# A change to a kernel

A Trainium2 kernel in Tile for eight cores. Each change is traced through the code before it is run; then its result is given, and at the end why.

## The inputs

From the reference program:

~~~python
D_MODEL = 1024
BATCH = 1
SEQ = 1024
DEPTH = 1
D_SSM = 1024
D_ATTN = 1024
D_MIX = D_SSM + D_ATTN
SSM_HEAD_DIM = 64
SSM_HEADS = D_SSM // SSM_HEAD_DIM
SSM_GROUPS = 2
SSM_HPG = SSM_HEADS // SSM_GROUPS
D_STATE = 128
D_CONV = 5
CHUNK = 128
CONV_CH = D_SSM + 2 * SSM_GROUPS * D_STATE
ATTN_HEAD_DIM = 64
ATTN_HEADS = D_ATTN // ATTN_HEAD_DIM
KV_HEADS = 4
Q_PER_KV = ATTN_HEADS // KV_HEADS
WINDOW = 128
BLK = 128
NUM_BUCKETS = 32
MAX_DISTANCE = 128
MAX_EXACT = 8
EPS = 1e-6
NEG_INF = -1e30
PROJ_SIZES = [
    D_SSM,
    CONV_CH,
    2 * SSM_HEADS,
    ATTN_HEADS * ATTN_HEAD_DIM,
    KV_HEADS * ATTN_HEAD_DIM,
    KV_HEADS * ATTN_HEAD_DIM,
    D_ATTN,
]
D_PROJ = int(sum(PROJ_SIZES))
PROJ_SPLITS = [int(s) for s in np.cumsum(PROJ_SIZES)[:-1]]
kernel_name = "hymba_ssd_swa_bidir_layer"
_drawn_inputs = setup_float32
def setup_float32(seed: int = 0) -> dict:
    key = jax.random.key(0)
    ks = jax.random.split(key, 16)
    f32 = jnp.float32
    x = jax.random.normal(ks[0], (BATCH, SEQ, D_MODEL), f32)
    norm_in_g = 1.0 + 0.02 * jax.random.normal(ks[1], (D_MODEL,), f32)
    w_in = jax.random.normal(ks[2], (D_MODEL, D_PROJ), f32) * D_MODEL ** -0.5
    conv_w = jax.random.normal(ks[3], (D_CONV, CONV_CH), f32) * D_CONV ** -0.5
    conv_b = 0.02 * jax.random.normal(ks[4], (CONV_CH,), f32)
    dt0 = jnp.exp(jax.random.uniform(ks[5], (2, SSM_HEADS), f32,
                                     math.log(1e-3), math.log(1e-1)))
    dt_bias = dt0 + jnp.log(-jnp.expm1(-dt0))
    a_log = jnp.log(jax.random.uniform(ks[6], (2, SSM_HEADS), f32, 1.0, 16.0))
    d_skip = 1.0 + 0.1 * jax.random.normal(ks[7], (SSM_HEADS,), f32)
    ssd_norm_g = 1.0 + 0.02 * jax.random.normal(ks[8], (D_SSM,), f32)
    rel_bias = 0.1 * jax.random.normal(ks[9], (NUM_BUCKETS, ATTN_HEADS), f32)
    sink = 0.5 * jax.random.normal(ks[10], (ATTN_HEADS,), f32)
    attn_norm_g = 1.0 + 0.02 * jax.random.normal(ks[11], (D_ATTN,), f32)
    w_out = jax.random.normal(ks[12], (DEPTH, D_MIX, D_MODEL), f32) * D_MIX ** -0.5
    final_norm_g = 1.0 + 0.02 * jax.random.normal(ks[13], (D_MODEL,), f32)
    return {"x": x, "norm_in_g": norm_in_g, "w_in": w_in, "conv_w": conv_w,
            "conv_b": conv_b, "dt_bias": dt_bias, "a_log": a_log, "d_skip": d_skip,
            "ssd_norm_g": ssd_norm_g, "rel_bias": rel_bias, "sink": sink,
            "attn_norm_g": attn_norm_g, "w_out": w_out, "final_norm_g": final_norm_g}
def setup_float32(seed=0):
    import zlib
    import numpy as np
    out = dict(_drawn_inputs(seed))
    spreads = {}
    factors = {'conv_b': 3.514,
     'ssd_norm_g': 6.181,
     'sink': 8.0,
     'attn_norm_g': 5.653,
     'final_norm_g': 2.738}
    for name, (base, spread) in spreads.items():
        noise = np.random.default_rng([zlib.crc32(name.encode()), seed]).standard_normal(out[name].shape)
        drawn = base * np.exp(spread * noise) if base else spread * noise
        out[name] = __import__('jax').numpy.asarray(drawn.astype(out[name].dtype))
    for name, factor in factors.items():
        out[name] = (out[name] * factor).astype(out[name].dtype)
    return out
def setup_inputs():
    return {k: jnp.asarray(v).astype(jnp.bfloat16) for k, v in setup_float32(0).items()}
~~~

## The kernel

This version passes the check below. Lines that stand in the diff are not repeated here, as marked.

~~~python
import math
import numpy as np
import ml_dtypes
from concourse import mybir
import concourse.bass as bass
from concourse.replica_groups import get_cc_xor_peer_info
BF = mybir.dt.bfloat16
F32 = mybir.dt.float32
ACT = mybir.ActivationFunctionType
ALU = mybir.AluOpType
AX = mybir.AxisListType
ET = mybir.EngineType
GROUPS = [list(range(8))]
EPS = 1e-6
_dbg = None
def dump(name, ap):
    if _dbg is not None:
        _dbg(name, ap)
def input_shard_spec():
    return {"x": (None, ("core_a", "core_b", "hbm"), None)}
def _consts():
    t = np.arange(128)
    eye = np.eye(128)
    ule = (t[:, None] <= t[None, :]).astype(np.float32)
    uge = (t[:, None] >= t[None, :]).astype(np.float32)
    sgt = (t[:, None] > t[None, :]).astype(np.float32)
    slt = (t[:, None] < t[None, :]).astype(np.float32)
    ones = np.ones((128, 128), np.float32)
    j = np.arange(512)
    rel = j - 255
    half = 16
    n = np.abs(rel)
    nf = np.maximum(n, 1).astype(np.float32)
    large = 8 + (np.log(nf / np.float32(8)) / np.float32(math.log(16.0)) * np.float32(8)).astype(np.int32)
    large = np.minimum(large, half - 1)
    bucket = (rel > 0).astype(np.int32) * half + np.where(n < 8, n, large)
    oh = np.zeros((128, 512), np.float32)
    inw = n <= 128
    oh[bucket[inw], j[inw]] = 1.0
# ... lines 40 to 59 stand in the diff
    w_out = ins["w_out"]
    def peer(logical, node, x):
        q = get_cc_xor_peer_info(logical, x, node_id_4=node)
        return dict(pid=q.peer_pid, routing_id=q.peer_routing_id, dma_engine_mask=q.peer_dma_mask)
    def ndma(logical, node, x):
        return bin(peer(logical, node, x)["dma_engine_mask"]).count("1")
# ... lines 66 to 85 stand in the diff
            return ps.tile(list(shape), dt, name=name, tag="A", bufs=6)
        def pt(name, shape=(128, 1024), dt=BF):
            return ps.tile(list(shape), dt, name=name, tag="T", bufs=2)
        def evac(out_ap, in_ap, eng):
            if eng == "V":
                V.tensor_copy(out=out_ap, in_=in_ap)
            else:
                S.activation(out_ap, in_ap, ACT.Copy)
        def after(inst, dep, why):
            tc.add_manual_dep(inst.ins, dep.ins.name,
                              mybir.DependencyInfo(mybir.DependencyClass.Sync, mybir.DependencyReason.DATA), reason=why)
        chain = []
        def big(eng, **kw):
            d = eng.dma_start(**kw)
            if len(chain) >= 4:
                after(d, chain[-4], "load window")
            chain.append(d)
            return d
        def wload(name, c0, n):
            t = st([128, 8, n], BF, name)
            for hh in range(4):
                big(nc.sync, out=t[:, hh * 2:(hh + 1) * 2, :],
                    in_=w_in[hh * 256:(hh + 1) * 256, c0:c0 + n].rearrange("(k p) c -> p k c", p=128))
            return t
        cst = st([128, 768], BF, "cst")
        oht = st([33, 512], BF, "oht")
        rb = st([33, 16], BF, "rb")
        cwr = st([6, 1536], BF, "cwr")
        cbr = st([1, 1024], BF, "cbr")
        gro = st([1, 1024], BF, "gro")
        gsm = st([16, 128], BF, "gsm")
        small = st([128, 96], BF, "small")
        cst32 = st([128, 4], F32, "cst32")
        P.memset(cst32[:, 0:1], EPS)
        P.memset(cst32[:, 1:2], 1.0)
        P.memset(cst32[:, 2:3], 4.0 * EPS)
        P.memset(cst32[:, 3:4], -0.5)
        NHALF = cst32[:, 3:4]
        P.memset(rb[:], 1.0)
        one_r = st([1, 128], BF, "one_r")
        P.memset(one_r[:], 1.0)
        EPSC = cst32[:, 0:1]
        ONE32 = cst32[:, 1:2]
        X1 = st([128, 1024], BF, "x1")
        nc.sync.dma_start(out=X1[:], in_=x[0, :, :])
        nc.scalar.dma_start(out=gro[:], in_=ins["norm_in_g"][:].unsqueeze(0))
        nc.sync.dma_start(out=cst[:], in_=cst_d[:, 0:768])
# ... lines 133 to 140 stand in the diff
        SGT = cst[:, 384:512]
        SLT = cst[:, 512:640]
# ... lines 143 to 157 stand in the diff
        nc.sync.dma_start(out=gsm[8:16, :], in_=ins["attn_norm_g"][:].rearrange("(k p) -> k p", p=128))
        Wxs.append(wload("Wxs1", 1536, 512))
# ... lines 160 to 165 stand in the diff
            S.activation(dst, ss, ACT.Ln, scale=1.0 / n, bias=EPSC)
            S.activation(dst, dst, ACT.Exp, scale=-0.5)
        junk = st([128, 1024], BF, "junk")
        def normed(src, n, tag):
            ss = st([n, 1], F32, "ss" + tag)
            rs = st([n, 1], F32, "rs" + tag)
            S.activation(junk[0:n, :], src[:], ACT.Square, accum_out=ss[:])
            S.activation(rs[:], ss[:], ACT.Ln, scale=1.0 / 1024, bias=EPSC[0:n])
            S.activation(rs[:], rs[:], ACT.Exp, scale=-0.5)
            return rs
        gin = st([128, 1024], BF, "gin")
        gbs = []
        for i in range(2):
            gb = pa("gb")
            T.matmul(gb[:], one_r[:], gro[:, i * 512:(i + 1) * 512], start=True, stop=True)
            gbs.append(gb)
        for i in range(2):
            evac(gin[:, i * 512:(i + 1) * 512], gbs[i][:], "V")
        rs1 = normed(X1, 128, "1")
        xn1 = st([128, 1024], BF, "xn1")
        V.tensor_tensor(out=xn1[:], in0=X1[:], in1=gin[:], op=ALU.mult)
        cps = pa("cps", (128, 72))
        for t in range(12):
            T.matmul(cps[:, t * 6:(t + 1) * 6], cwr[:, t * 128:(t + 1) * 128], cst[0:6, 0:6], start=True, stop=True)
        cw = st([128, 12, 6], F32, "cw")
        V.tensor_copy(out=cw[:].rearrange("p a b -> p (a b)"), in_=cps[:])
        V.tensor_scalar(out=xn1[:], in0=xn1[:], scalar1=rs1[:], scalar2=None, op0=ALU.mult)
        warm = pa("warm")
        for i in range(3):
            T.matmul(warm[:], I, cst[:, 0:512], start=True, stop=True)
        dg = st([128, 12, 5, 128], BF, "dg")
        def diag(t, eng):
            if eng == "P":
                P.tensor_tensor(out=dg[:, t, :, :], in0=I.unsqueeze(1).to_broadcast([128, 5, 128]),
                                in1=cw[:, t, 0:5].unsqueeze(2).to_broadcast([128, 5, 128]), op=ALU.mult)
                return
            for k in range(5):
                if eng == "V":
                    V.tensor_scalar(out=dg[:, t, k, :], in0=I, scalar1=cw[:, t, k:k + 1], scalar2=None, op0=ALU.mult)
                else:
# ... lines 206 to 213 stand in the diff
        xrecv, krecv, recv = cc.sems
        ring_send(cc, xrecv, (xh[0:2, :], X1[126:128, :]), (xh[2:4, :], X1[0:2, :]))
        ring_wait(cc, xrecv, [xh[:]])
        for t in (10, 11):
            diag(t, "P")
        tp1 = pt("tpx1")
        for k in range(8):
# ... lines 221 to 228 stand in the diff
            for k in range(8):
                T.matmul(kp[:, hf * 128:(hf + 1) * 128], Wkv[:, k, hf * 128:(hf + 1) * 128], hT[:, k, OWN], start=(k == 0), stop=(k == 7))
        evac(kvs[:, 0:256], kp[:], "S")
        vp = pa("vp", (128, 256))
# ... lines 233 to 249 stand in the diff
        tphv = tph[:].rearrange("p (k s) -> p k s", k=8)
        evac(hT[:, :, 0:2], tphv[:, :, 0:2], "V")
        evac(hT[:, :, 130:132], tphv[:, :, 2:4], "V")
        u = st([128, 32], F32, "u")
        V.tensor_tensor(out=u[:], in0=dps[:], in1=small[:, 0:32], op=ALU.add)
        nu = st([128, 32], F32, "nu")
        V.scalar_tensor_tensor(out=nu[:], in0=u[:], scalar=-1.0, in1=u[:], op0=ALU.mult, op1=ALU.min)
        eu = st([128, 32], F32, "eu")
        S.activation(eu[:], nu[:], ACT.Exp)
        lu = st([128, 32], F32, "lu")
        S.activation(lu[:], eu[:], ACT.Ln, bias=ONE32)
        diag(4, "S")
        diag(8, "V")
        dt = st([128, 32], F32, "dt")
# ... lines 264 to 269 stand in the diff
            n = len(tiles)
            for i, t in enumerate(tiles):
                for k in range(8):
                    T.matmul(pp[:, i * 132:(i + 1) * 132], wt[:, k, c0 + i * 128:c0 + (i + 1) * 128], hT[:, k, HAL],
                             start=(k == 0), stop=(k == 7))
            evac(xpre[:, tiles[0]:tiles[0] + n, :].rearrange("p a b -> p (a b)"), pp[:, 0:n * 132], eng)
        bc = st([128, 4, 128], BF, "bc")
        def conv_bc(i):
            pc = pa("pc", (128, 128))
            for k in range(5):
                T.matmul(pc[:], dg[:, 8 + i, k, :], xpre[:, 8 + i, k:k + 128], start=(k == 0), stop=(k == 4))
            S.activation(bc[:, i, :], pc[:], ACT.Silu, bias=cw[:, 8 + i, 5:6])
        xs = st([128, 1024], BF, "xs")
        def conv_xs(hf):
            pc = pa("pcx")
            T.matmul(pc[:], ONES[0:1, :], cbr[:, hf * 512:(hf + 1) * 512], start=True, stop=False)
            for t in range(4):
                for k in range(5):
                    T.matmul(pc[:, t * 128:(t + 1) * 128], xpre[:, hf * 4 + t, k:k + 128], dg[:, hf * 4 + t, k, :],
                             start=False, stop=(k == 4 and t == 3))
            S.activation(xs[:, hf * 512:(hf + 1) * 512], pc[:], ACT.Silu)
        proj_pre([8, 9], Wbc, 0, "V")
        diag(9, "V")
        proj_pre([10, 11], Wbc, 256, "V")
        cps2 = pa("cps2", (128, 96))
        T.matmul(cps2[:, 0:16], ULE, a[:, 0:16], start=True, stop=True)
        T.matmul(cps2[:, 16:32], UGE, a[:, 16:32], start=True, stop=True)
        T.matmul(cps2[:, 32:64], ONES, a[:], start=True, stop=True)
        T.matmul(cps2[:, 64:80], SGT, a[:, 0:16], start=True, stop=True)
        T.matmul(cps2[:, 80:96], SLT, a[:, 16:32], start=True, stop=True)
        ecs = st([128, 96], F32, "ecs")
        S.activation(ecs[:], cps2[:], ACT.Exp)
        S.preload_act_table_set("silu_and_others")
        wd = st([128, 32], F32, "wd")
        V.tensor_tensor(out=wd[:], in0=dt[:], in1=ecs[:, 64:96], op=ALU.mult)
        for t in (5, 6, 7):
            diag(t, "V")
        af = st([128, 16, 128], BF, "af")
        ab = st([128, 16, 128], BF, "ab")
        def bc128(o, c, m, q, eng):
# ... lines 310 to 324 stand in the diff
        proj_pre([3], Wxs[0], 384, "S")
        conv_xs(0)
        cbp = pa("cbp", (128, 256))
        for g in range(2):
            T.matmul(cbp[:, g * 128:(g + 1) * 128], bc[:, g, :], bc[:, 2 + g, :], start=True, stop=True)
        gps = pa("gps", (128, 16))
        T.matmul(gps[:], gsm[:], cst[0:16, 0:16], start=True, stop=True)
        gcol = st([128, 16], F32, "gcol")
# ... lines 333 to 341 stand in the diff
        cbb = st([128, 2, 128], BF, "cbb")
        cbv = cbp[:].rearrange("p (g l) -> p g l", g=2)
# ... lines 344 to 350 stand in the diff
            big(nc.sync, out=biasT[:, hh * 4:(hh + 1) * 4, 0:384], in_=bass.AP(vd, hh * 4 * 512, [[1, 128], [512, 4], [1, 384]]))
        Wz = [wload(f"Wz{i}", 512 * i, 512) for i in range(2)]
        Wga = [wload(f"Wga{i}", 4128 + 512 * i, 512) for i in range(2)]
        xs3 = xs[:].rearrange("p (h d) -> p h d", h=16)
        Xf = st([128, 16, 64], BF, "Xf")
        Xb = st([128, 16, 64], BF, "Xb")
        xsD = st([128, 16, 64], BF, "xsD")
        Xfd = st([128, 16, 64], BF, "Xfd")
        Xbd = st([128, 16, 64], BF, "Xbd")
        def xmul(o, w, c, g, eng):
            hs = slice(g * 8, (g + 1) * 8)
            eng.tensor_tensor(out=o[:, hs, :], in0=xs3[:, hs, :],
                              in1=w[:, c + g * 8:c + (g + 1) * 8].unsqueeze(2).to_broadcast([128, 8, 64]), op=ALU.mult)
        def state(g):
            for di, Xd in ((0, Xfd), (1, Xbd)):
                sp = pa("sp")
                T.matmul(sp[:], Bsn[:, g, :], Xd[:, g * 8:(g + 1) * 8, :].rearrange("p a b -> p (a b)"), start=True, stop=True)
                evac(snd[:, g * 4:(g + 1) * 4, di * 128:(di + 1) * 128], sp[:].rearrange("p (d f) -> p d f", d=4), "VS"[di])
        xmul(Xfd, wd, 0, 0, V)
        xmul(Xbd, wd, 16, 0, V)
        proj_pre([4, 5, 6], Wxs[1], 0, "V")
        proj_pre([7], Wxs[1], 384, "S")
        state(0)
        conv_xs(1)
        zs = st([128, 1024], BF, "zs")
# ... lines 376 to 389 stand in the diff
        rdec = st([128, 8, 4], F32, "rdec")
        P.tensor_tensor(out=rdec[:, :, 0:2], in0=rcv[:, :, 256:258], in1=rcv[:, :, 260:262], op=ALU.add)
        P.tensor_tensor(out=rdec[:, ::-1, 2:4], in0=rcv[:, :, 258:260], in1=rcv[:, :, 262:264], op=ALU.add)
        S.preload_act_table_set("exp_and_others")
        E = st([128, 16, 128], BF, "E")
        def e_block(q):
            gp = pa("gp")
            T.matmul(gp[:], SGT, af[:, q * 4:(q + 1) * 4, :].rearrange("p a b -> p (a b)"), start=True, stop=False)
            T.matmul(gp[:], SLT, ab[:, q * 4:(q + 1) * 4, :].rearrange("p a b -> p (a b)"), start=False, stop=True)
            S.activation(E[:, q * 4:(q + 1) * 4, :].rearrange("p a b -> p (a b)"), gp[:], ACT.Exp)
        Sf = st([128, 16, 128], BF, "Sf")
        Sb = st([128, 16, 128], BF, "Sb")
        def s_mul(g):
            hs = slice(g * 8, (g + 1) * 8)
            V.tensor_tensor(out=Sf[:, hs, :], in0=E[:, hs, :], in1=cbf[:, g, :].unsqueeze(1).to_broadcast([128, 8, 128]), op=ALU.mult)
            V.tensor_tensor(out=Sb[:, hs, :], in0=E[:, hs, :], in1=cbb[:, g, :].unsqueeze(1).to_broadcast([128, 8, 128]), op=ALU.mult)
        snd2 = st([128, 8, 256], BF, "snd2")
        car = st([128, 8, 4, 64], F32, "car")
        P.memset(car[:, 0], 0.0)
        rfl = rcv[:]
        for stp in range(7):
            cf, cb_ = stp, 7 - stp
            inc_ = bass.AP(rfl.tensor, rfl.offset + cf * 264, [list(rfl.ap[0]), [(cb_ - cf) * 264 + 128, 2], [1, 128]])
            nxt = car[:, stp + 1].rearrange("p (r h) d -> p r (h d)", r=2)
            if stp == 0:
                P.tensor_copy(out=nxt, in_=inc_)
                continue
            P.tensor_tensor(out=car[:, stp + 1], in0=car[:, stp], in1=rdec[:, stp, :].unsqueeze(2).to_broadcast([128, 4, 64]), op=ALU.mult)
            P.tensor_tensor(out=nxt, in0=nxt, in1=inc_, op=ALU.add)
        for b, src in ((1, kvs[:, 0:256]), (0, knb[:, 0, 0:256]), (2, knb[:, 1, 0:256])):
            sv = src.rearrange("p (h s) -> p h s", h=2)
# ... lines 421 to 441 stand in the diff
        sss = st([128, 2], F32, "sss")
        rs_ = st([128, 2], F32, "rs_")
        def y_diag(g):
            yps[g] = yp = pa("yp")
# ... lines 446 to 467 stand in the diff
            t = st([128, 4, 1024], BF, f"Wo{i}")
            r0 = i * 512
            for hh in range(4):
                big(nc.sync, out=t[:, hh:hh + 1, :], in_=w_out[0, r0 + hh * 128:r0 + (hh + 1) * 128, :].rearrange("(k p) c -> p k c", p=128))
            Wo.append(t)
        gfin = st([128, 1024], BF, "gfin")
        nc.sync.dma_start(out=gfin[:], in_=ins["final_norm_g"][:].partition_broadcast(128))
        nsk = st([128, 16], F32, "nsk")
        V.tensor_scalar(out=nsk[:], in0=small[:, 80:96], scalar1=-1.0, scalar2=None, op0=ALU.mult)
        for hh in range(2):
            hs = slice(hh * 8, (hh + 1) * 8)
            V.tensor_scalar(out=biasT[:, hs, 0:128], in0=biasT[:, hs, 0:128], scalar1=edge[:, 1:2], scalar2=None, op0=ALU.add)
            V.tensor_scalar(out=biasT[:, hs, 256:384], in0=biasT[:, hs, 256:384], scalar1=edge[:, 0:1], scalar2=None, op0=ALU.add)
        nm = st([128, 16], F32, "nm")
        den = st([128, 16], F32, "den")
        oat = st([128, 16, 64], BF, "oat")
        heads = [(hf, j, aa) for hf in range(2) for j in range(4) for aa in range(2)]
        SP, LG, PB, PT_, OP = {}, {}, {}, {}, {}
        def hid(i):
            hf, j, aa = heads[i]
            return hf * 8 + aa * 4 + j
        def a_scores(i):
            hf, j, aa = heads[i]
            h = hid(i)
            SP[i] = pa("sps", (128, 384))
            T.matmul(SP[i][:].rearrange("p (b s) -> p b s", b=3), qT[:, hf * 4 + (j % 2) * 2 + j // 2, :], kpad[:, :, hf * 2 + aa, :],
                     start=True, stop=True)
            LG[i] = sb.tile([128, 384], F32, name="lg", tag="lg", bufs=3)
            V.tensor_tensor_reduce(out=LG[i][:], in0=SP[i][:], in1=biasT[:, h, ::-1], scale=1.0, scalar=nsk[:, h:h + 1],
                                   op0=ALU.add, op1=ALU.min, accum_out=nm[:, h:h + 1])
        rd = st([128, 16], F32, "rd")
        def a_exp(i):
            h = hid(i)
            PB[i] = sb.tile([128, 384], BF, name="pb", tag="pb", bufs=4)
            S.activation(PB[i][:], LG[i][:], ACT.Exp, bias=nm[:, h:h + 1], scale=-1.0, accum_out=den[:, h:h + 1])
            if i % 8 == 7:
                hs = slice(hid(i) // 8 * 8, hid(i) // 8 * 8 + 8)
                es = st([128, 8], F32, f"es{i // 8}")
                V.tensor_tensor(out=es[:], in0=nm[:, hs], in1=nsk[:, hs], op=ALU.subtract)
                S.activation(es[:], es[:], ACT.Exp)
                V.tensor_tensor(out=es[:], in0=es[:], in1=den[:, hs], op=ALU.add)
                V.reciprocal(out=rd[:, hs], in_=es[:])
        def a_tr(i):
            tpp = pt("tpp", (128, 384))
            for b in range(3):
                T.transpose(tpp[:, b * 128:(b + 1) * 128], PB[i][:, b * 128:(b + 1) * 128], I)
            PT_[i] = sb.tile([128, 384], BF, name="pT", tag="pT", bufs=4)
            evac(PT_[i][:], tpp[:], "VSV"[i % 3])
        def a_pv(i):
            hf, j, aa = heads[i]
            h = hid(i)
            if i % 8 == 0:
                OP[hf] = pa("op_")
            kv = hf * 2 + aa
            for b in range(3):
                T.matmul(OP[hf][:, (h % 8) * 64:(h % 8 + 1) * 64], PT_[i][:, b * 128:(b + 1) * 128], vvb[b][:, kv * 64:(kv + 1) * 64],
                         start=(b == 0), stop=(b == 2))
            if i % 8 == 7:
                hs = slice(hf * 8, (hf + 1) * 8)
                V.tensor_tensor(out=oat[:, hs, :], in0=OP[hf][:].rearrange("p (h d) -> p h d", h=8),
                                in1=rd[:, hs].unsqueeze(2).to_broadcast([128, 8, 64]), op=ALU.mult)
        def y_off(g):
# ... lines 530 to 545 stand in the diff
        GP, TH = {}, {}
        def g_mm(i, ks):
            W = (Wz + Wga)[i]
            if ks == 0:
                GP[i] = pa("gap")
            for k in range(ks * 4, ks * 4 + 4):
                T.matmul(GP[i][:], hT[:, k, OWN], W[:, k, :], start=(k == 0), stop=(k == 7))
        def g_silu2(i):
            TH[i] = st([128, 512], F32, f"th{i % 2}")
            S.activation(TH[i][:], GP[i][:], ACT.Tanh, scale=0.5)
            dst = (zs, gas)[i // 2]
            V.scalar_tensor_tensor(out=dst[:, i % 2 * 512:(i % 2 + 1) * 512], in0=TH[i][:], scalar=1.0, in1=GP[i][:], op0=ALU.add, op1=ALU.mult)
        def a_gate(hf):
            sl = slice(hf * 512, (hf + 1) * 512)
            V.tensor_tensor(out=ya[:, sl], in0=ya[:, sl], in1=gas[:, sl], op=ALU.mult)
            S.activation(junk[:, sl], ya[:, sl], ACT.Square, accum_out=ssa[:, hf:hf + 1])
        def y_gate(g):
            sl = slice(g * 512, (g + 1) * 512)
            S.activation(junk[:, sl], ys[:, sl], ACT.Square, accum_out=sss[:, g:g + 1])
# ... lines 565 to 618 stand in the diff
            if L1 <= i < 16 + L1:
                a_exp(i - L1)
            if L2 <= i < 16 + L2:
                a_tr(i - L2)
            if i >= L3:
                a_pv(i - L3)
                if i - L3 == 15:
                    a_gate(1)
            if i == 16:
# ... lines 628 to 667 stand in the diff
            nc.sync.dma_start(out=outr[:, :, 0, :], in_=mine[:].rearrange("p (c f) -> p c f", c=4))
            for c in range(4):
                for arm in tc.SwitchCoreId([ET.Pool], n=256):
                    if arm.logical % 8 == 0:
                        total = sum(ndma(arm.logical ^ k, arm.node_id_4, k) for k in range(1, 8))
                        cc.wait_inc(sems[c], total, acquire=[every[:, c]])
                nc.sync.dma_start(out=outr[:, c, 1:8, :], in_=every[:, c, 1:8, :])
~~~

## The check

Each version is built for the chip and then run in the instruction-level simulator with its race detector on. The run must end, and the outputs must be finite and agree with the reference within bounds. A version can fail by a data race, a semaphore race, a deadlock, NaN or inf, wrong values, a read of memory that it has not written, or a refusal by the build. The simulator fills memory that was never written with NaN and refuses most reads of bytes that still belong to an earlier tile. Tile gives a tile its slot at its first write; tiles of one tag take their slots in the order in which the code first writes them, while other ready work may be reordered; a deadlock over slots is found when the kernel is built.

## Change 1, to the kernel above

~~~diff
--- before.py
+++ after.py
@@ -40,20 +40,11 @@
     oh[32, ~inw] = -1e30
     oh = np.concatenate([oh[:, 510::-1], oh[:, 511:]], axis=1)
     return np.concatenate([eye, ule, uge, sgt, slt, ones, oh], axis=1).astype(ml_dtypes.bfloat16)
-def _edges():
-    e = np.zeros((8, 6), np.float32)
-    e[0, 0] = 1e30
-    e[7, 1] = 1e30
-    e[:, 2:6] = 1.0
-    e[0, 2:4] = 0.0
-    e[7, 4:6] = 0.0
-    return e
 def kernel(tc, ins, outs):
     nc = tc.nc
     out = outs[0]
     V, S, P, T = nc.vector, nc.scalar, nc.gpsimd, nc.tensor
     cst_d = nc.inline_tensor(_consts(), name="cst_tab")
-    edge_d = nc.inline_tensor(_edges(), name="edge_tab")
     vd = nc.dram_tensor("vd_scratch", [16, 512], BF)
     x = ins["x"]
     w_in = ins["w_in"]
@@ -66,20 +57,23 @@
     def ring_send(cc, recv, to_next, to_prev):
         for arm in tc.SwitchCoreId([ET.Pool], n=256):
             r = arm.logical % 8
-            up, dn = r ^ ((r + 1) % 8), r ^ ((r + 7) % 8)
-            cc.remote_dma(to_next[0], to_next[1], remote_sem=recv, **peer(arm.logical, arm.node_id_4, up))
-            cc.remote_dma(to_prev[0], to_prev[1], remote_sem=recv, **peer(arm.logical, arm.node_id_4, dn))
+            if r < 7:
+                cc.remote_dma(to_next[0], to_next[1], remote_sem=recv, **peer(arm.logical, arm.node_id_4, r ^ (r + 1)))
+            if r > 0:
+                cc.remote_dma(to_prev[0], to_prev[1], remote_sem=recv, **peer(arm.logical, arm.node_id_4, r ^ (r - 1)))
     def ring_wait(cc, recv, acquire):
         for arm in tc.SwitchCoreId([ET.Pool], n=256):
             r = arm.logical % 8
-            up, dn = r ^ ((r + 1) % 8), r ^ ((r + 7) % 8)
-            n = ndma(arm.logical ^ up, arm.node_id_4, up) + ndma(arm.logical ^ dn, arm.node_id_4, dn)
+            n = 0
+            for o in (r - 1, r + 1):
+                if 0 <= o < 8:
+                    n += ndma(arm.logical ^ r ^ o, arm.node_id_4, r ^ o)
             cc.wait_inc(recv, n, acquire=acquire)
     with tc.sbuf_pool(name="sb", bufs=1) as sb, tc.psum_pool(name="ps", bufs=1) as ps, \
             tc.manual_schedule(engines={ET.PE, ET.DVE, ET.Activation, ET.Pool, ET.SP}):
         SHARE = {"every": "dg", "Wo0": "Wbc", "Wo1": "Wxs0", "Wo2": "Wxs1", "Wo3": "Wq0", "Sf": "af", "Sb": "ab",
                  "yt00": "Xf", "yt01": "Xb", "yt10": "Xfd", "yt11": "Xbd", "snd2": "snd", "yd": "E", "oat": "xhn",
-                 "zs": "gin", "mine": "xn1", "t32": "yd", "car": "Wkv", "gfin": "xs", "gas": "xn1", "th0": "xpre", "th1": "Wq1"}
+                 "zs": "gin", "mine": "xn1", "res": "Wz0", "fin": "Wz1", "car": "Wkv", "gfin": "xs", "gas": "xn1", "th0": "xpre", "th1": "Wq1"}
         def st(shape, dt, name):
             return sb.tile(shape, dt, name=name, tag=SHARE.get(name, name))
         def pa(name, shape=(128, 512), dt=F32):
@@ -133,8 +127,6 @@
         S.preload_act_table_set("natural_log_exp_and_others")
         nc.scalar.dma_start(out=cwr[0:5, :], in_=ins["conv_w"][:, :])
         nc.scalar.dma_start(out=cwr[5:6, :], in_=ins["conv_b"][:].unsqueeze(0))
-        edge = st([128, 6], F32, "edge")
-        edgeh = st([4, 1], F32, "edgeh")
         I = cst[:, 0:128]
         ULE = cst[:, 128:256]
         UGE = cst[:, 256:384]
@@ -143,15 +135,12 @@
         ONES = cst[:, 640:768]
         Wkv = wload("Wkv", 3616, 512)
         Wbc = wload("Wbc", 2048, 544)
-        pid = nc.sync.partition_id()
-        nc.sync.dma_start(out=edgeh[:], in_=edge_d[bass.ds(pid, 1), 2:6].squeeze(0).unsqueeze(1))
+        nc.sync.dma_start(out=oht[:], in_=cst_d[0:33, 768:1280])
+        nc.sync.dma_start(out=rb[0:32, :], in_=ins["rel_bias"][:, :])
         nc.sync.dma_start(out=small[:, 32:64], in_=ins["a_log"][:, :].flatten().partition_broadcast(128))
         nc.sync.dma_start(out=small[:, 0:32], in_=ins["dt_bias"][:, :].flatten().partition_broadcast(128))
-        nc.sync.dma_start(out=edge[:], in_=edge_d[bass.ds(pid, 1), :].squeeze(0).partition_broadcast(128))
         nc.sync.dma_start(out=cbr[:], in_=ins["conv_b"][0:1024].unsqueeze(0))
         Wxs = [wload("Wxs0", 1024, 512)]
-        nc.sync.dma_start(out=oht[:], in_=cst_d[0:33, 768:1280])
-        nc.sync.dma_start(out=rb[0:32, :], in_=ins["rel_bias"][:, :])
         nc.sync.dma_start(out=small[:, 64:80], in_=ins["d_skip"][:].partition_broadcast(128))
         nc.sync.dma_start(out=small[:, 80:96], in_=ins["sink"][:].partition_broadcast(128))
         nc.sync.dma_start(out=gsm[0:8, :], in_=ins["ssd_norm_g"][:].rearrange("(k p) -> k p", p=128))
@@ -160,6 +149,7 @@
         Wq = [wload("Wq0", 2592, 512)]
         biasT = st([128, 16, 384], BF, "biasT")
         xh = st([4, 1024], BF, "xh")
+        V.memset(xh[:], 0.0)
         kpad = st([128, 3, 4, 128], BF, "kpad")
         negA = st([128, 32], F32, "negA")
         def rstd_of(dst, ss, n):
@@ -206,8 +196,14 @@
                     S.activation(dg[:, t, k, :], I, ACT.Copy, scale=cw[:, t, k:k + 1])
         OWN = slice(2, 130)
         HAL = slice(0, 132)
+        edge = st([128, 2], F32, "edge")
+        for arm in tc.SwitchCoreId([ET.Pool], n=256):
+            r = arm.logical % 8
+            P.memset(edge[:, 0:1], 1e30 if r == 0 else 0.0)
+            P.memset(edge[:, 1:2], 1e30 if r == 7 else 0.0)
         hT = st([128, 8, 132], BF, "hT")
         knb = st([128, 2, 512], BF, "knb")
+        V.memset(knb[:], 0.0)
         rcv = st([128, 8, 264], BF, "rcv")
         cm = tc.collective(replica_groups=GROUPS, shared_outs=[xh[:], knb[:], rcv[:]], sems=3)
         cc = cm.__enter__()
@@ -221,8 +217,11 @@
             T.transpose(tp1[:, k * 128:(k + 1) * 128], xn1[:, k * 128:(k + 1) * 128], I)
         tpv = tp1[:].rearrange("p (k s) -> p k s", k=8)
         xhn = st([4, 1024], BF, "xhn")
+        rsh = normed(xh, 4, "h")
         evac(hT[:, 0:4, 2:130], tpv[:, 0:4, :], "V")
         evac(hT[:, 4:8, 2:130], tpv[:, 4:8, :], "S")
+        V.tensor_tensor(out=xhn[:], in0=xh[:], in1=gin[0:4, :], op=ALU.mult)
+        V.tensor_scalar(out=xhn[:], in0=xhn[:], scalar1=rsh[:], scalar2=None, op0=ALU.mult)
         kvs = st([128, 512], BF, "kvs")
         kp = pa("kp", (128, 256))
         for hf in range(2):
@@ -233,17 +232,17 @@
         for k in range(8):
             T.matmul(vp[:], hT[:, k, OWN], Wkv[:, k, 256:512], start=(k == 0), stop=(k == 7))
         evac(kvs[:, 256:512], vp[:], "S")
-        ring_send(cc, krecv, (knb[:, 0, :], kvs[:]), (knb[:, 1, :], kvs[:]))
         for t in (0, 1, 2, 3):
             diag(t, "P")
+        ring_send(cc, krecv, (knb[:, 0, :], kvs[:]), (knb[:, 1, :], kvs[:]))
         P.memset(kpad[:], 0.0)
-        rsh = normed(xh, 4, "h")
-        V.tensor_tensor(out=xhn[:], in0=xh[:], in1=gin[0:4, :], op=ALU.mult)
-        V.tensor_scalar(out=xhn[:], in0=xhn[:], scalar1=rsh[:], scalar2=edgeh[:], op0=ALU.mult, op1=ALU.mult)
         S.activation(negA[:], small[:, 32:64], ACT.Exp)
         dps = pa("dps", (128, 32))
         for k in range(8):
             T.matmul(dps[:], hT[:, k, OWN], Wbc[:, k, 512:544], start=(k == 0), stop=(k == 7))
+        vps = pa("vps", (16, 512))
+        T.matmul(vps[:], rb[:], oht[:], start=True, stop=True)
+        vsb = st([16, 512], BF, "vsb")
         tph = pt("tph", (128, 32))
         for k in range(8):
             T.transpose(tph[:, k * 4:(k + 1) * 4], xhn[:, k * 128:(k + 1) * 128], I[0:4, 0:4])
@@ -264,6 +263,7 @@
         V.scalar_tensor_tensor(out=dt[:], in0=u[:], scalar=0.0, in1=lu[:], op0=ALU.max, op1=ALU.add)
         a = st([128, 32], BF, "a")
         V.scalar_tensor_tensor(out=a[:], in0=dt[:], scalar=-1.0, in1=negA[:], op0=ALU.mult, op1=ALU.mult)
+        V.tensor_scalar(out=vsb[:], in0=vps[:], scalar1=-1.0, scalar2=None, op0=ALU.mult)
         xpre = st([128, 12, 132], BF, "xpre")
         def proj_pre(tiles, wt, c0, eng):
             pp = pa("pp_pre", (128, 3 * 132))
@@ -310,15 +310,15 @@
             hs = slice(q * 8, (q + 1) * 8)
             eng.tensor_tensor(out=o[:, hs, :], in0=a[:, c + q * 8:c + (q + 1) * 8].unsqueeze(2).to_broadcast([128, 8, 128]),
                               in1=m.unsqueeze(1).to_broadcast([128, 8, 128]), op=ALU.mult)
-        for q in range(2):
-            bc128(af, 0, ULE, q, P)
-            bc128(ab, 16, UGE, q, P)
+        bc128(af, 0, ULE, 0, P)
+        bc128(ab, 16, UGE, 0, V)
         snd = st([128, 8, 264], BF, "snd")
         cdv = ecs[:, 32:64].rearrange("p (r d h) -> p d r h", r=2, d=8)
         shi = snd[:, :, 256:260].rearrange("p d (r h) -> p d r h", r=2)
         slo = snd[:, :, 260:264].rearrange("p d (r h) -> p d r h", r=2)
         P.tensor_copy(out=shi, in_=cdv)
         P.tensor_tensor(out=slo, in0=cdv, in1=shi, op=ALU.subtract)
+        bc128(af, 0, ULE, 1, P)
         for i in range(4):
             conv_bc(i)
         proj_pre([0, 1, 2], Wxs[0], 0, "V")
@@ -333,9 +333,6 @@
         tpb = pt("tpb", (128, 256))
         for g in range(2):
             T.transpose(tpb[:, g * 128:(g + 1) * 128], bc[:, g, :], I)
-        vps = pa("vps", (16, 512))
-        T.matmul(vps[:], rb[:], oht[:], start=True, stop=True)
-        vsb = st([16, 512], BF, "vsb")
         Bsn = st([128, 2, 128], BF, "Bsn")
         V.tensor_copy(out=Bsn[:].rearrange("p a b -> p (a b)"), in_=tpb[:])
         cbf = st([128, 2, 128], BF, "cbf")
@@ -344,7 +341,6 @@
         V.tensor_tensor(out=cbf[:], in0=cbv, in1=ULE.unsqueeze(1).to_broadcast([128, 2, 128]), op=ALU.mult)
         V.tensor_tensor(out=cbb[:], in0=cbv, in1=UGE.unsqueeze(1).to_broadcast([128, 2, 128]), op=ALU.mult)
         V.tensor_copy(out=gcol[:], in_=gps[:])
-        V.tensor_scalar(out=vsb[:], in0=vps[:], scalar1=-1.0, scalar2=None, op0=ALU.mult)
         nc.sync.dma_start(out=vd[:, :], in_=vsb[:])
         Wq.append(wload("Wq1", 3104, 512))
         for hh in range(4):
@@ -376,14 +372,28 @@
         gas = st([128, 1024], BF, "gas")
         xmul(Xfd, wd, 0, 1, V)
         xmul(Xbd, wd, 16, 1, V)
+        bc128(ab, 16, UGE, 1, V)
+        qT = st([128, 8, 128], BF, "qT")
+        def qproj(hf):
+            qp = pa("qp")
+            for j in range(4):
+                for k in range(8):
+                    T.matmul(qp[:, j * 128:(j + 1) * 128], Wq[hf][:, k, j * 128:(j + 1) * 128], hT[:, k, OWN], start=(k == 0), stop=(k == 7))
+            qv = qp[:].rearrange("p (a m s) -> p a m s", a=2, m=2)
+            for e in range(2):
+                for aa in range(2):
+                    o_ = qT[aa * 64:(aa + 1) * 64, hf * 4 + e * 2:hf * 4 + e * 2 + 2, :]
+                    i_ = qv[e * 64:(e + 1) * 64, aa]
+                    if e == aa:
+                        V.tensor_scalar(out=o_, in0=i_, scalar1=-0.125, scalar2=None, op0=ALU.mult)
+                    else:
+                        S.activation(o_, i_, ACT.Copy, scale=-0.125)
+        qproj(0)
         xmul(Xf, dt, 0, 0, P)
         xmul(Xb, dt, 16, 0, P)
         xmul(xsD, small, 64, 0, P)
         state(1)
         inc = cc.remote_dma_broadcast_einops(rcv[:], snd[:], remote_sem=recv, rearrange="R p S f -> S p R f")
-        xmul(Xf, dt, 0, 1, P)
-        xmul(Xb, dt, 16, 1, P)
-        xmul(xsD, small, 64, 1, P)
         ring_wait(cc, krecv, [knb[:]])
         cc.wait_inc(recv, inc, acquire=[rcv[:]])
         cm.__exit__(None, None, None)
@@ -421,21 +431,6 @@
             V.tensor_copy(out=kpad[0:64, b, 0::2, :], in_=sv[0:64])
             V.tensor_copy(out=kpad[64:128, b, 1::2, :], in_=sv[64:128])
         vvb = [knb[:, 0, 256:512], kvs[:, 256:512], knb[:, 1, 256:512]]
-        qT = st([128, 8, 128], BF, "qT")
-        def qproj(hf):
-            qp = pa("qp")
-            for j in range(4):
-                for k in range(8):
-                    T.matmul(qp[:, j * 128:(j + 1) * 128], Wq[hf][:, k, j * 128:(j + 1) * 128], hT[:, k, OWN], start=(k == 0), stop=(k == 7))
-            qv = qp[:].rearrange("p (a m s) -> p a m s", a=2, m=2)
-            for e in range(2):
-                for aa in range(2):
-                    o_ = qT[aa * 64:(aa + 1) * 64, hf * 4 + e * 2:hf * 4 + e * 2 + 2, :]
-                    i_ = qv[e * 64:(e + 1) * 64, aa]
-                    if e == aa:
-                        V.tensor_scalar(out=o_, in0=i_, scalar1=-0.125, scalar2=None, op0=ALU.mult)
-                    else:
-                        S.activation(o_, i_, ACT.Copy, scale=-0.125)
         yd = st([128, 1024], F32, "yd")
         yps, yos = {}, {}
         ys = st([128, 1024], BF, "ys")
@@ -446,22 +441,22 @@
             T.matmul(yp[:], I, xsD[:, g * 8:(g + 1) * 8, :].rearrange("p a b -> p (a b)"), start=True, stop=False)
             for h in range(8):
                 T.matmul(yp[:, h * 64:(h + 1) * 64], Sf[:, g * 8 + h, :], Xf[:, g * 8 + h, :], start=False, stop=False)
-                T.matmul(yp[:, h * 64:(h + 1) * 64], Sb[:, g * 8 + h, :], Xb[:, g * 8 + h, :], start=False, stop=(h == 7))
-        def y_evac(g):
-            evac(yd[:, g * 512:(g + 1) * 512], yps[g][:], "S")
+                T.matmul(yp[:, h * 64:(h + 1) * 64], Sb[:, g * 8 + h, :], Xb[:, g * 8 + h, :], start=False, stop=False)
         rcv2 = st([128, 8, 256], BF, "rcv2")
         r2v = rcv2[:].rearrange("p c (d f) -> p c d f", d=2)
         def a2a2():
-            S.activation(snd2[:, :, 0:128].rearrange("p c (h d) -> p c h d", h=2), car[:, :, 0:2, :], ACT.Copy)
-            S.activation(snd2[:, ::-1, 128:256].rearrange("p c (h d) -> p c h d", h=2), car[:, :, 2:4, :], ACT.Copy)
+            P.tensor_copy(out=snd2[:, :, 0:128].rearrange("p c (h d) -> p c h d", h=2), in_=car[:, :, 0:2, :])
+            P.tensor_copy(out=snd2[:, ::-1, 128:256].rearrange("p c (h d) -> p c h d", h=2), in_=car[:, :, 2:4, :])
             with tc.collective(replica_groups=GROUPS, shared_outs=[rcv2[:]], sems=1) as cc:
                 (recv,) = cc.sems
                 inc = cc.remote_dma_broadcast_einops(rcv2[:], snd2[:], remote_sem=recv, rearrange="R p S f -> S p R f")
+                xmul(Xf, dt, 0, 1, P)
+                xmul(Xb, dt, 16, 1, P)
+                xmul(xsD, small, 64, 1, P)
                 cc.wait_inc(recv, inc, acquire=[rcv2[:]])
         a2a2()
-        every = st([128, 4, 8, 256], BF, "every")
-        P.memset(every[:], 0.0)
-        qproj(0)
+        every32 = st([128, 4096], F32, "every")
+        P.memset(every32[:], 0.0)
         qproj(1)
         Wo = []
         for i in range(4):
@@ -530,16 +525,21 @@
             for di in range(2):
                 yos[g, di] = yo = pa("yo")
                 T.matmul(yo[:].rearrange("p (c f) -> p c f", c=4), bc[:, 2 + g, :], r2v[:, g * 4:(g + 1) * 4, di, :], start=True, stop=True)
+        YT = {}
         def y_scale(g):
             tmp = []
             for di in range(2):
-                tt = st([128, 8, 64], F32, f"yt{g}{di}")
+                tt = st([128, 8, 64], BF, f"yt{g}{di}")
                 V.tensor_tensor(out=tt[:], in0=yos[g, di][:].rearrange("p (h d) -> p h d", h=8),
                                 in1=ecs[:, di * 16 + g * 8:di * 16 + g * 8 + 8].unsqueeze(2).to_broadcast([128, 8, 64]), op=ALU.mult)
                 tmp.append(tt[:].rearrange("p a b -> p (a b)"))
+            YT[g] = tmp
+        def y_sum(g):
+            y_diag(g)
+            for di in range(2):
+                T.matmul(yps[g][:], I, YT[g][di], start=False, stop=(di == 1))
             sl = slice(g * 512, (g + 1) * 512)
-            P.tensor_tensor(out=tmp[1], in0=tmp[1], in1=yd[:, sl], op=ALU.add)
-            P.tensor_tensor(out=yd[:, sl], in0=tmp[0], in1=tmp[1], op=ALU.add)
+            S.activation(yd[:, sl], yps[g][:], ACT.Copy)
             P.tensor_tensor(out=ys[:, sl], in0=yd[:, sl], in1=zs[:, sl], op=ALU.mult)
         ssa = st([128, 2], F32, "ssa")
         ya = oat[:].rearrange("p a b -> p (a b)")
@@ -565,54 +565,69 @@
             P.tensor_scalar(out=rs_[:, g:g + 1], in0=sss[:, g:g + 1], scalar1=1.0 / 512, scalar2=4.0 * EPS, op0=ALU.mult, op1=ALU.add)
             P.tensor_tensor(out=rs_[:, g:g + 1], in0=rs_[:, g:g + 1], in1=NHALF, op=ALU.pow)
             P.tensor_tensor(out=ys[:, sl], in0=ys[:, sl], in1=rs_[:, g:g + 1].to_broadcast([128, 512]), op=ALU.mult)
-        yT = {}
-        oacc = []
-        def o_tr(which, y):
+        yT = [st([128, 8, 128], BF, f"yT{i}") for i in range(2)]
+        oacc, aacc = [], []
+        res = st([128, 1024], F32, "res")
+        def o_tr(which, y, ks, engs):
             tp = pt("tpy")
-            for k in range(8):
+            for k in ks:
                 T.transpose(tp[:, k * 128:(k + 1) * 128], y[:, k * 128:(k + 1) * 128], I)
-            yT[which] = st([128, 8, 128], BF, f"yT{which}")
-            for hh in range(2):
-                ks = slice(hh * 4, (hh + 1) * 4)
-                V.tensor_tensor(out=yT[which][:, ks, :], in0=tp[:].rearrange("p (k s) -> p k s", k=8)[:, ks, :],
-                                in1=gcol[:, which * 8 + hh * 4:which * 8 + hh * 4 + 4].unsqueeze(2).to_broadcast([128, 4, 128]), op=ALU.mult)
+            tv = tp[:].rearrange("p (k s) -> p k s", k=8)
+            k = ks[0]
+            for e in engs:
+                if e == "S":
+                    S.activation(yT[which][:, k, :], tv[:, k, :], ACT.Copy, scale=gcol[:, which * 8 + k:which * 8 + k + 1])
+                    k += 1
+                else:
+                    V.tensor_tensor(out=yT[which][:, k:k + e, :], in0=tv[:, k:k + e, :],
+                                    in1=gcol[:, which * 8 + k:which * 8 + k + e].unsqueeze(2).to_broadcast([128, e, 128]), op=ALU.mult)
+                    k += e
         def o_x():
             oacc.extend([pa("oacc0"), pa("oacc1")])
             for i in range(2):
                 T.matmul(oacc[i][:], I, X1[:, i * 512:(i + 1) * 512], start=True, stop=False)
-        def o_mm(js):
-            for j in js:
-                which = 0 if j < 4 else 1
-                for i in range(2):
-                    for kk in (2 * j, 2 * j + 1):
-                        T.matmul(oacc[i][:], yT[which][:, kk % 8, :], Wo[kk // 4][:, kk % 4, i * 512:(i + 1) * 512],
-                                 start=False, stop=(kk == 15))
+        def o_mm(i, ks):
+            for k in ks:
+                T.matmul(oacc[i][:], yT[0][:, k, :], Wo[k // 4][:, k % 4, i * 512:(i + 1) * 512], start=False, stop=(k == 7))
+        def o_res(i):
+            S.activation(res[:, i * 512:(i + 1) * 512], oacc[i][:], ACT.Copy)
+        def a_mm(i, ks):
+            if not aacc:
+                aacc.extend([pa("aacc0"), pa("aacc1")])
+            for k in ks:
+                T.matmul(aacc[i][:], yT[1][:, k, :], Wo[2 + k // 4][:, k % 4, i * 512:(i + 1) * 512], start=(k == 0), stop=(k == 7))
         L1, L2, L3 = 1, 3, 5
         fill = {}
         def at(i, f, *a):
             fill.setdefault(i, []).append(lambda: f(*a))
         at(0, e_block, 0)
         at(0, e_block, 1)
-        at(1, s_mul, 0)
         at(1, e_block, 2)
         at(2, e_block, 3)
-        at(3, s_mul, 1)
-        at(3, y_diag, 0)
-        at(4, y_evac, 0)
-        at(5, y_diag, 1)
-        at(6, y_evac, 1)
+        at(2, s_mul, 0)
+        at(4, s_mul, 1)
         for i in range(4):
-            at(6 + 2 * i, g_mm, i, 0)
-            at(7 + 2 * i, g_mm, i, 1)
-            at(8 + 2 * i, g_silu2, i)
+            at(3 + 2 * i, g_mm, i, 0)
+            at(4 + 2 * i, g_mm, i, 1)
+            at(5 + 2 * i, g_silu2, i)
+        at(10, y_off, 0)
+        at(11, y_scale, 0)
+        at(11, y_off, 1)
+        at(12, y_sum, 0)
+        at(12, y_scale, 1)
+        at(13, y_sum, 1)
         at(13, a_gate, 0)
-        at(12, y_off, 0)
-        at(12, y_scale, 0)
-        at(13, y_off, 1)
-        at(13, y_scale, 1)
-        at(16, y_gate, 0)
-        at(17, y_gate, 1)
-        at(20, o_tr, 0, ys)
+        at(14, y_gate, 0)
+        at(15, y_gate, 1)
+        at(15, o_tr, 1, ya, range(0, 4), (4,))
+        at(17, o_tr, 0, ys, range(8), (4, 4))
+        at(17, o_x)
+        at(18, o_mm, 0, range(8))
+        at(18, o_res, 0)
+        at(19, o_mm, 1, range(8))
+        at(19, o_res, 1)
+        at(20, a_mm, 0, range(4))
+        at(20, a_mm, 1, range(4))
         for i in range(16 + L3):
             if i < 16:
                 a_scores(i)
@@ -628,40 +643,38 @@
                 S.preload_act_table_set("natural_log_exp_and_others")
             for f in fill.get(i, ()):
                 f()
-        o_x()
-        o_mm(range(0, 4))
+        o_tr(1, ya, range(4, 8), (2, "S", "S"))
+        a_mm(0, range(4, 8))
+        a_mm(1, range(4, 8))
         ra = st([128, 1], F32, "ra")
         V.tensor_tensor(out=ra[:], in0=ssa[:, 0:1], in1=ssa[:, 1:2], op=ALU.add)
         S.activation(ra[:], ra[:], ACT.Ln, scale=1.0 / 1024, bias=cst32[:, 2:3])
         S.activation(ra[:], ra[:], ACT.Exp, scale=-0.5)
-        V.tensor_scalar(out=ya, in0=ya, scalar1=ra[:], scalar2=None, op0=ALU.mult)
-        o_tr(1, ya)
-        o_mm(range(4, 6))
-        for i in range(2):
-            for kk in range(12, 16):
-                T.matmul(oacc[i][:], yT[1][:, kk % 8, :], Wo[kk // 4][:, kk % 4, i * 512:(i + 1) * 512], start=False, stop=(kk == 15))
         fs = st([128, 2], F32, "fs")
         fr = st([128, 1], F32, "fr")
-        t32 = st([128, 1024], F32, "t32")
+        fin = st([128, 1024], F32, "fin")
         mine = st([128, 1024], BF, "mine")
         HV = [slice(0, 512), slice(512, 1024)]
-        S.activation(junk[:, HV[0]], oacc[0][:], ACT.Square, accum_out=fs[:, 0:1])
-        S.activation(junk[:, HV[1]], oacc[1][:], ACT.Square, accum_out=fs[:, 1:2])
+        for i in range(2):
+            V.scalar_tensor_tensor(out=fin[:, HV[i]], in0=aacc[i][:], scalar=ra[:], in1=res[:, HV[i]], op0=ALU.mult, op1=ALU.add)
+            S.activation(junk[:, HV[i]], fin[:, HV[i]], ACT.Square, accum_out=fs[:, i:i + 1])
+        t32 = fin
         V.tensor_scalar(out=fr[:], in0=fs[:, 0:1], scalar1=1.0 / 1024, scalar2=EPS, op0=ALU.mult, op1=ALU.add)
         for i in range(2):
-            V.tensor_tensor(out=t32[:, HV[i]], in0=oacc[i][:], in1=gfin[:, HV[i]], op=ALU.mult)
+            V.tensor_tensor(out=t32[:, HV[i]], in0=fin[:, HV[i]], in1=gfin[:, HV[i]], op=ALU.mult)
         fr2 = st([128, 1], F32, "fr2")
         S.activation(fr2[:], fs[:, 1:2], ACT.Ln, scale=1.0 / 1024, bias=fr[:])
         S.activation(fr[:], fr2[:], ACT.Exp, scale=-0.5)
         V.tensor_scalar(out=mine[:, HV[0]], in0=t32[:, HV[0]], scalar1=fr[:], scalar2=None, op0=ALU.mult)
         S.activation(mine[:, HV[1]], t32[:, HV[1]], ACT.Copy, scale=fr[:])
+        every = every32[:].bitcast(BF).rearrange("p (c r f) -> p c r f", c=4, r=8)
         outr = out[0].rearrange("(r p) (c f) -> p c r f", p=128, c=4)
-        with tc.collective(replica_groups=GROUPS, shared_outs=[every[:]], sems=4) as cc:
+        with tc.collective(replica_groups=GROUPS, shared_outs=[every], sems=4) as cc:
             sems = cc.sems
             for arm in tc.SwitchCoreId([ET.Pool], n=256):
                 r = arm.logical % 8
                 if r == 0:
-                    cc.wait_entry_barrier(synchronizes=[every[:]])
+                    cc.wait_entry_barrier(synchronizes=[every])
                     continue
                 for c in range(4):
                     cc.remote_dma(every[:, c, r, :], mine[:, c * 256:(c + 1) * 256], remote_sem=sems[c], **peer(arm.logical, arm.node_id_4, r))
~~~

### Trace

1. Hunks in order.
 - `_edges`, `edge_d` and `edgeh` go. `edge` becomes [128,2], filled on Pool inside a core switch.
 - `ring_send` and `ring_wait` drop the wraparound neighbours (sems `xrecv`, `krecv`).
 - `SHARE`: the `t32` entry goes; `res` takes tag `Wz0` and `fin` takes `Wz1`. The entries `"yt00": "Xf", "yt01": "Xb", "yt10": "Xfd", "yt11": "Xbd"` stay.
 - Loads of `oht` and `rb` move earlier; `xh` and `knb` get VectorE memsets.
 - The `xhn` computation moves up and `ring_send(krecv)` moves below four Pool diags.
 - `vps`/`vsb` move up. `bc128` for `ab` goes to VectorE, with its second half later. `qT`/`qproj(0)` move up.
 - Second-half `xmul` calls for `Xf`, `Xb` and `xsD` move into `a2a2`; the `snd2` copies go to Pool.
 - `y_evac` goes. `every` becomes `every32`, viewed by bitcast.
 - `yt*` become BF. A new `y_sum` calls `y_diag` and then adds YT through PE.
 - `o_tr`, `o_mm`, `o_res` and `a_mm` are reworked, the `at` schedule changes, and the tail uses `fin` and `res`.

2. Ring counts. For r=0, `ring_send` issues only to core 1, and `ring_wait` loops over o=-1 (skipped) and o=1, giving `ndma(0^0^1, node, 1)`, the sender's mask. For r=3, o=2 gives sender 3^3^2=2 with x=1, and o=4 gives sender 4 with x=7. Core 2 sends up with 2^3=1 and core 4 sends down with 4^3=7. For r=7 only o=6 counts, with x=1, and core 6 sends with 6^7=1. Each wait matches the increments sent to it.

3. Who writes the halves nobody sends now? Core 0 gets no rows in `xh[0:2]` and no `knb[:, 0]`. `V.memset(xh[:], 0.0)` and `V.memset(knb[:], 0.0)` stand before `tc.collective(... shared_outs=[xh[:], knb[:], rcv[:]])`, so those bytes hold zeros. `normed(xh, 4, "h")` on a zero row gives Ln(EPS), which is finite, and the product is zero, as the old 0.0 edge factor gave. `edge` columns 0 and 1 keep their meaning in the `biasT` adds, where `edge[:, 1:2]` and `edge[:, 0:1]` are read.

4. Moved projections. `vps` reads `rb` and `oht`; their loads stand before it, and `P.memset(rb[:], 1.0)` precedes the 32-row load. `vsb` is written from `vps` before `vd` is stored. `qproj(0)` reads `Wq[0]` and `hT[:, k, OWN]`, both filled. Tag `Wq0` passes to `Wo3` only after that. The operands are PSUM reads on VectorE and ScalarE, which may access PSUM.

5. Pool and GpSimd operands. `P.tensor_copy(out=snd2...)` reads `car` in SBUF, so no PSUM is touched. The moved `xmul(..., 1, P)` calls write heads 8..15 of `Xf`, `Xb` and `xsD`; their first reader is `y_diag(1)`, issued much later. `bc128(ab, 16, UGE, 1, V)` precedes `e_block(2)`, which reads `ab[:, 8:12]`. These places hold.

6. Now the shared tags around `y_scale`. `Xf` is [128,16,64] BF, 2048 bytes per partition, in a pool with `bufs=1`. `yt00` is [128,8,64] BF, 1024 bytes, on that same tag through `SHARE`. The tag therefore has exactly one slot, and `yt00` obtains it at its first write, once every access to `Xf` is finished. The same holds for `yt01` and `Xb`.

7. When are `Xf` and `Xb` last read? The only calls of `y_diag` are now inside `y_sum`. The removed lines are `at(3, y_diag, 0)` and `at(5, y_diag, 1)`, which formerly finished the reads before `at(12, y_scale, 0)`. The new table is:
 - `at(10, y_off, 0)`
 - `at(11, y_scale, 0)`, `at(11, y_off, 1)`
 - `at(12, y_sum, 0)`, `at(12, y_scale, 1)`
 - `at(13, y_sum, 1)`

8. Run by hand. Trip i=11: `V.tensor_tensor(out=tt[:], in0=yos[0, 0]...)` is the first write of `yt00`, tag `Xf`; the next trip of `di` writes `yt01`, tag `Xb`. Trip i=12: `y_sum(0)` calls `y_diag(0)`, whose matmuls read `Xf[:, g * 8 + h, :]` for h=0..7 and `Xb` likewise, then issues `T.matmul(yps[0][:], I, YT[0][di], ...)`. Trip i=13: `y_sum(1)` calls `y_diag(1)`, reading `Xf` and `Xb` at heads 8..15. So `Xf` is still live at i=11 and up to i=13, while its only slot is demanded at i=11.

9. Could PE run ahead and free the slot before VectorE's write? `y_diag(0)` alone could: it needs `Sf`, `Sb`, `xsD`, `Xf`, `Xb` and a bank, none of them from `yt00`. The last reads are in `y_diag(1)`, though. PE is listed in `tc.manual_schedule(engines={ET.PE, ET.DVE, ...})`, so its stream keeps the written order, and before `y_diag(1)` it holds the two matmuls with moving operand `YT[0][0]` and `YT[0][1]`. Those need `yt00` and `yt01` written. The circle is: `yt00` write (VectorE) → release of `Xf` → `y_diag(1)` matmuls (PE) → `YT[0]` matmuls (PE, earlier) → `yt00` write. No timing opens it. VectorE also stops at that write, so its later work is behind it.

10. Could it be a stale read instead, with the slot handed over at i=11? The release of a tile depends on all its accessors, the later `y_diag` reads included, so the slot is not handed over early. The stated rule is that such a slot deadlock is found at build. A refused read of `Xf` is the weaker alternative.

11. Second pair: `yt10` on `Xfd` and `yt11` on `Xbd`. Their last readers are the `state(1)` matmuls, long before i=12. This pair is free, so only the g=0 pair closes a circle.

12. The other new shares. `res` on `Wz0` (8192 bytes against 4096) is first written by `o_res(0)` at i=18; `Wz0` was last read by `g_mm(0, 1)` at i=4. `fin` on `Wz1` comes in the tail; `Wz1` was last read at i=6. `yd` on `E`: `E` was last read by `s_mul(1)` at i=4 and `yd` is first written at i=12. `every32` is 16384 bytes, as the old [4,8,256] BF was, and its bitcast view keeps those bytes initialised.

13. PSUM tag `A`, six banks. `oacc0` and `oacc1` appear at i=17 and are evacuated at 18 and 19; `aacc` comes at 20 beside `op_`. At i=11 to 13, four `yo`, one `op_` or its successor, and `sps` or `yp` compete. `yo` banks for g=0 return only after `y_scale(0)`, which is itself stuck. This adds pressure but is not needed for the finding.

14. The output algebra: `ra` is applied after the projection through `scalar=ra[:]`, a per-row factor, so it commutes with the matmul, and `res` carries X1 plus the SSM part. Nothing wrong appears here.

15. Weighing: the `Xf`/`Xb` slot circle is certain on every schedule and met while building, before any simulated value or race could show. The forecast is a slot deadlock at build; a refused stale read of `Xf` ranks second.

Verdict before the run: it deadlocks (chance of passing: 4 in 100).

### Result

The version deadlocked.

~~~text
concourse.bass_interp.DeadlockException: Deadlock detected!
Tile yt00_2913 (needed by I-2914, InstTensorTensor from kernel.py::533) is waiting for a slot of tag 'Xf' of pool 'sb' (bufs=1); all of that tag's slots are held by Xf_2189.
Tile yp_2937 (needed by I-2938, InstMatmult from kernel.py::441) is waiting for a slot of tag 'A' of pool 'ps' (bufs=6); all of that tag's slots are held by op__2771, sps_2921, yo_2891, yo_2893, yo_2917, yo_2919.
If the tiles on a line above must be live at the same time, raise bufs= for their tag or give some of them another tag.
Core 0, ins I-2916, InstTensorTensor from kernel.py::533 deadlocked waiting for instruction I-2914, InstTensorTensor from kernel.py::533 to start in instruction I-2916
Core 0, ins I-2924, InstCustomDveAnt from kernel.py::491 deadlocked waiting for instruction I-2916, InstTensorTensor from kernel.py::533 to start in instruction I-2924
Core 0, ins I-2932, InstTensorCopy from kernel.py::85 deadlocked waiting for instruction I-2924, InstCustomDveAnt from kernel.py::491 to start in instruction I-2932
Core 0, ins I-2936, InstTensorTensor from kernel.py::522 deadlocked waiting for instruction I-2932, InstTensorCopy from kernel.py::85 to start in instruction I-2936
Core 0, ins I-2939, InstMatmult from kernel.py::443 deadlocked waiting for instruction I-2938, InstMatmult from kernel.py::441 to start in instruction I-2939
Core 0, ins I-2940, InstMatmult from kernel.py::444 deadlocked waiting for instruction I-2939, InstMatmult from kernel.py::443 to start in instruction I-2940
Core 0, ins I-2940, InstMatmult from kernel.py::444 deadlocked waiting for instruction I-2938, InstMatmult from kernel.py::441 to start in instruction I-2940
Core 0, ins I-2941, InstMatmult from kernel.py::443 deadlocked waiting for instruction I-2940, InstMatmult from kernel.py::444 to start in instruction I-2941
[cut]
~~~

## Trying a fix

Steps 6 to 9 found this fault. In the message yt00_2913 (I-2914) waits for the one 'Xf' slot held by Xf_2189; yp_2937's full tag 'A' follows, since I-2916 cannot free the g=0 yo banks. The early `yt` tiles need tags whose readers are finished: `Xfd` and `Xbd`, reused for g=1 after `y_sum(0)`.

~~~diff
--- before.py
+++ after.py
@@ -73,5 +73,5 @@
             tc.manual_schedule(engines={ET.PE, ET.DVE, ET.Activation, ET.Pool, ET.SP}):
         SHARE = {"every": "dg", "Wo0": "Wbc", "Wo1": "Wxs0", "Wo2": "Wxs1", "Wo3": "Wq0", "Sf": "af", "Sb": "ab",
-                 "yt00": "Xf", "yt01": "Xb", "yt10": "Xfd", "yt11": "Xbd", "snd2": "snd", "yd": "E", "oat": "xhn",
+                 "yt00": "Xfd", "yt01": "Xbd", "yt10": "Xfd", "yt11": "Xbd", "snd2": "snd", "yd": "E", "oat": "xhn",
                  "zs": "gin", "mine": "xn1", "res": "Wz0", "fin": "Wz1", "car": "Wkv", "gfin": "xs", "gas": "xn1", "th0": "xpre", "th1": "Wq1"}
         def st(shape, dt, name):
~~~

`Xfd` and `Xbd` are last read in `state(1)`, so `y_scale(0)` can write. `y_scale(1)` then waits for the `YT[0]` matmuls of `y_sum(0)`, which stand earlier and need nothing from it. Both slots keep 2048 bytes. In tag 'A', `y_scale(0)` frees two yo banks before `yp` asks, so six suffice. The remaining risk is a second fault in the reworked tail or the `every32` view that the build deadlock hid. Chance of passing: 87 in 100.

The patched version passed the check.

The pass confirms that `Xfd` and `Xbd` are free by trip 11 and that six tag `A` slots suffice; the patched version was not run on a chip. The patch cures the fault and keeps the change. It gives up the overlap of `y_scale(1)`'s writes with the `YT[0]` matmuls, which own tags for `yt00` and `yt01` would keep. The cause's "I-2916 cannot free the g=0 yo banks" is loose: I-2914 reads one of them, I-2916 the other.

## Why change 1 failed

The deciding rule is that a tile takes its slot at its first write and, in a tag with one slot (`bufs=1`), only once every access to the tag's earlier tile has finished. It comes from "The check" and from the message. Before the change, `at(3, y_diag, 0)` and `at(5, y_diag, 1)` put the last reads of `Xf` and `Xb` ahead of `at(12, y_scale, 0)`, so the one-slot sharing was safe.

On a chip. The build stops while the instructions are being ordered, so no program exists and nothing reaches a chip.

The trace in hindsight. Steps 7 to 9 decided it, by the trips and by the order of the PE stream.

Step 9 is false in "`y_diag(0)` alone could", with its inputs "none of them from `yt00`". The bank depends on that tile: four of the six tag `A` slots are `yo`, which wait for `y_scale`, and `sps` and `op_` wait for VectorE work queued behind it. Step 13 saw this pressure and rightly called it "not needed for the finding": with the `yt` tags moved, six slots were enough.

Step 10's open doubt, a stale read of `Xf` instead, is settled: the slot was not handed over. Step 11 holds, and the patched version rests on it: `Xfd` and `Xbd` are free by then, and serve `yt00` and `yt01` as well.

To carry over. When a change moves the last reads of a tile later, check each tile that shares its tag: where no other slot of the tag is free, its first write must not be needed before those reads can run. Count the PSUM slots the moved reader itself needs at that trip as well.
